# A change to a kernel

A Trainium2 kernel in raw Bass. Each change is traced through the code before it is run; then its result is given, and at the end why.

## The inputs

From the reference program:

~~~python
D_MODEL = 1024
BATCH = 1
SEQ = 512
DEPTH = 2
N_MIXERS = 2
N_RWKV_LAYERS = (DEPTH + N_MIXERS - 1) // N_MIXERS
N_DIFF_LAYERS = DEPTH // N_MIXERS
NORM_EPS = 1e-6
RW_HEAD = 64
RW_HEADS = D_MODEL // RW_HEAD
RW_WIDTH = RW_HEADS * RW_HEAD
RW_N_PROJ = 4
RW_N_MIX = 6
DECAY_LORA = max(32, int(round(1.8 * D_MODEL ** 0.5 / 32)) * 32)
ICLR_LORA = max(32, int(round(1.8 * D_MODEL ** 0.5 / 32)) * 32)
GN_EPS = 64e-5
DA_HEADS = 8
DA_QK_DIM = D_MODEL // DA_HEADS // 2
DA_V_DIM = 2 * DA_QK_DIM
DA_WIDTH = DA_HEADS * DA_V_DIM
DA_SUBLN_EPS = 1e-5
ROPE_THETA = 10000.0
Q_BLOCK = 128
PLE_DIM = 256
N_A_LAYERS = DEPTH // 2
N_B_LAYERS = DEPTH - N_A_LAYERS
CONV_WIDTH = 3
N_HEADS = 8
HEAD_DIM = 64
ATT_WIDTH = N_HEADS * HEAD_DIM
RMS_EPS = 1e-6
_drawn_inputs = setup_inputs
def setup_inputs(seed=0):
    out = dict(first_inputs(seed))
    for name, value in second_inputs(seed + 1).items():
        if name != "x":
            out[name + "_2"] = value
    return out
def setup_inputs(seed=0):
    import zlib
    import numpy as np
    out = dict(_drawn_inputs(seed))
    spreads = {}
    factors = {'rw_w1': 8.0,
     'rw_w2': 8.0,
     'rw_ln_b': 4.214,
     'da_lq1': 5.644,
     'da_lk1': 8.0,
     'da_lq2': 4.533,
     'da_lk2': 7.668,
     'pe_norm': 3.185,
     'norm_kv_2': 8.0,
     'norm_b_2': 7.831,
     'norm_f_2': 2.868}
    for name, (base, spread) in spreads.items():
        noise = np.random.default_rng([zlib.crc32(name.encode()), seed]).standard_normal(out[name].shape)
        drawn = base * np.exp(spread * noise) if base else spread * noise
        out[name] = __import__('jax').numpy.asarray(drawn.astype(out[name].dtype))
    for name, factor in factors.items():
        out[name] = (out[name] * factor).astype(out[name].dtype)
    return out
~~~

## The kernel

This version passes the check below. Parts that the changes do not touch are left out, as marked.

~~~python
import math
from contextlib import ExitStack
import numpy as np
import concourse.bass as bass
from concourse import mybir
P = 128
F32 = mybir.dt.float32
F32R = mybir.dt.float32r
ALU = mybir.AluOpType
ACT = mybir.ActivationFunctionType
AX = mybir.AxisListType
TOK = 512
DM = 1024
NT = DM // P
# ... lines 15 to 28 left out
(G_RW, MU_R, MU_K, MU_V, MU_G, MU_W, MU_A, W0, A0, K_K, K_A, R_K, LN_W, LN_B, G_DA,
# ... lines 30 to 41 left out
def constant_tables():
# ... lines 43 to 76 left out
    keep = np.ones((P, TOK), np.float32)
    keep[:, ::CH] = 0.0
    return {"consts": consts, "spread_heads": spread_heads, "spread_rows": spread_rows,
            "rope_table": np.ascontiguousarray(rope), "keep": keep}
RUN_PLE = ((0, 0), (34, 40))
RUN_K, RUN_R, RUN_V, RUN_GATE = (2, 8), (10, 16), (18, 24), (26, 32)
RUN_RWO, RUN_PE0 = (36, 48), (44, 56)
RUN_DA, RUN_DG = (52, 64), (76, 88)
RUN_DAO, RUN_PE1 = (84, 96), (92, 104)
RUN_CC, RUN_CX, RUN_CB, RUN_CG = (100, 112), (108, 120), (116, 128), (124, 136)
RUN_CO, RUN_SB, RUN_BO = (132, 144), (140, 152), (156, 168)
# ... lines 88 to 92 left out
A_K, A_R, A_V, A_GATE, A_RWO, A_PE0, A_DA, A_DAO, A_PE1, A_CONV, A_CO, A_KV, A_QG, A_BO = range(0, 14 * NT, NT)
# ... lines 94 to 98 left out
class Clock:
    def __init__(self, eng, sem):
        self.eng, self.sem, self.n, self.trip = eng, sem, 0, None
# ... lines 102 to 107 left out
    def step(self, ins):
        ins.then_inc(self.sem, 1)
        self.n += 1
        self.eng.wait_ge(self.sem, self.n if self.trip is None else self.trip * self.per + self.n)
# ... lines 112 to 120 left out
def row(buf, j):
    return buf[:, j, :] if isinstance(j, int) else buf[:, bass.ds(j, 1), :]
def emit(nc, ctx, a, out):
    base = (nc.sbuf_base + 31) // 32 * 32
    at = [0]
# ... lines 126 to 129 left out
    def resident(name, shape, dtype=F32):
        t = place(name, shape, dtype, at[0])
        at[0] += (int(np.prod(shape[1:])) * 4 + 31) // 32 * 32
        return t
    CST = resident("consts", [P, CONST_W])
    PRM = resident("params", [P, 256])
    STAT_KA = PRM[:, 216:216 + NT]
    NST = PRM[:, 224:224 + 2 * TT]
    G_TWO = PRM[:, 240:240 + NT]
# ... lines 139 to 143 left out
    a_at = at[0]
    AHI = resident("a_hi", [P, NT, TOK], F32R)
    ALO = resident("a_lo", [P, NT, TOK], F32R)
    x_at = at[0]
    XT = resident("x_t", [P, NT, TOK])
    RB = resident("rstd", [P, TOK])
    SQ = resident("squares", [P, 2, TOK])
    ACC = resident("sum_squares", [P, TOK])
    arena = at[0]
# ... lines 153 to 223 left out
    PS = ctx.enter_context(nc.psum_tensor("banks", [P, 8, TOK], F32))
    BANK = [PS[:, n, :] for n in range(8)]
    made = {}
    def sem(name):
        if name not in made:
            made[name] = ctx.enter_context(nc.semaphore(name))
        return made[name]
# ... lines 231 to 262 left out
    def prm(g, j=0):
        c = g * NT + j
        return PRM[:, c:c + 1] if isinstance(c, int) else PRM[:, bass.ds(c, 1)]
# ... lines 266 to 281 left out
    def _(sp):
# ... lines 283 to 316 left out
        sp.dma_start(KEEP[:, :], a["keep"]).then_inc(sem("tables_in"), 16)
# ... lines 318 to 337 left out
        sp.dma_start(D_XT.rearrange("j p t -> p j t"), XT[:, :, :]).then_inc(sem("x_spilled"), 16)
# ... lines 339 to 409 left out
        sp.dma_start(XT[:, :, :], D_XT.rearrange("j p t -> p j t")).then_inc(sem("x_spilled"), 16)
# ... lines 411 to 418 left out
        weights(a["pe_w_gate"][0], RUN_PE0[0], 1)
        sp.wait_ge(sem("act_ready"), A_RWO + NT)
# ... lines 421 to 425 left out
        weights(a["pe_w_gate"][0], RUN_PE0[0] + 4, 1, DM // 2)
# ... lines 427 to 434 left out
        weights(a["pe_w_gate"][1], RUN_PE1[0], 1)
        sp.wait_ge(sem("act_ready"), A_DAO + NT)
        sp.dma_start(PP[:, :, :], D_PLE[1].rearrange("j p t -> p j t")).then_inc(sem("pp_in"), 16)
        weights(a["pe_w_gate"][1], RUN_PE1[0] + 4, 1, DM // 2)
        win = a["w_in_a_2"][0]
        weights(win, RUN_CC[0], 2, 1 * DM)
# ... lines 441 to 459 left out
    def _(pool):
# ... lines 461 to 474 left out
        low, up = slice(0, CH), slice(CH, P)
        def place_kt(c):
            if c:
                pool.wait_ge(sem("w_mm"), c)
            for h, hp in enumerate((low, up)):
                pool.tensor_copy(XA[hp, :, h, :], KRX[hp, 0, :, chunk(c)]).then_inc(sem("kt_placed"), 1)
                pool.wait_ge(sem("kt_placed"), 2 * c + h + 1)
        def place_v(dst, n):
            for h, hp in enumerate((up, low)):
# ... lines 484 to 498 left out
        def scale_state(c):
            pool.wait_ge(sem("state_done"), 2 * c)
            for h, hp in enumerate((low, up)):
# ... lines 502 to 530 left out
    def _(pe):
        def split_product(dst, g_slot, block_at, k_act, first, last, buf=0):
            hi, lo = block_at(WHI[:, g_slot]), block_at(WLO[:, g_slot])
            a_hi, a_lo = ACTS[buf]
# ... lines 535 to 612 left out
        def rw_slot(s, middle=None):
            run, j = divmod(s, NT)
# ... lines 615 to 617 left out
            for k in range(NT):
                if j == 0:
                    pe.wait_ge(sem("act_ready"), A_K + NT * run + k + 1)
# ... lines 621 to 623 left out
                if k == 3 and middle is not None:
                    middle()
            last.then_inc(sem("mm_done"), 1)
        low, up = slice(0, CH), slice(CH, P)
        def lora_in(k):
            for n, (mix, rows_) in enumerate(((MIXW, low), (MIXA, up))):
# ... lines 630 to 632 left out
        def lora_out(j):
# ... lines 634 to 637 left out
            for n, rows_ in enumerate((low, up)):
# ... lines 639 to 672 left out
        def block_a(j):
# ... lines 674 to 676 left out
            for m in range(TT):
                o = slice(m * CH, (m + 1) * CH)
                for q, rows_ in enumerate((low, up)):
                    for h, hp in enumerate((low, up)):
# ... lines 681 to 740 left out
        def products(c, g):
# ... lines 742 to 745 left out
            for m4 in range(4):
                j, o = 4 * g + m4, slice(m4 * P, (m4 + 1) * P)
                kr = [KRX[hp, :, j, chunk(c)] for hp in (low, up)]
                for rows_, even, odd in ((low, 0, 1), (up, 1, 0)):
                    pe.matmul(xb[0][rows_, o], NKX[low, even, j, chunk(c)], kr[0], start=True, stop=True, skip_group_check=True)
# ... lines 751 to 758 left out
        def w_of(c):
# ... lines 760 to 764 left out
            for j in range(NT):
                for h, hp in enumerate((low, up)):
# ... lines 767 to 793 left out
        def u_of(c):
            pe.wait_ge(sem("corner_kept"), 4 * (c // 2) + 4)
            pe.wait_ge(sem("w_kept"), 2 * c + 2)
            for j in range(NT):
                for h, hp in enumerate((low, up)):
# ... lines 799 to 801 left out
        def s_of(c):
# ... lines 803 to 805 left out
            for j in range(NT):
                for h, hp in enumerate((low, up)):
# ... lines 808 to 810 left out
        def y_at(h, j):
            return YB[h][(low, up)[(h + j) % 2]][:, tile_cols(j)]
        def y_state(c):
# ... lines 814 to 818 left out
            for j in range(NT):
                for h, hp in enumerate((low, up)):
# ... lines 821 to 885 left out
        for n in range(2, 5):
            second_embedding(n)
        pe.wait_ge(sem("gn_rstd"), 2)
        def root_spread(j):
            head_spread(BANK[4 + j % 4], SPREADHR2, RKC2, j).then_inc(sem("gn_bcast"), 1)
        def bonus_add(j):
            pe.wait_ge(sem("gn_scaled"), j + 1)
            pe.matmul(BANK[4 + j % 4], IDENT, BVT[:, j, :], start=False, stop=True, skip_group_check=True
                      ).then_inc(sem("gn_bcast"), 1)
        for j in range(4):
            root_spread(j)
        second_embedding(5)
        second_embedding(6)
        bonus_add(2)
        second_embedding(7)
        def after_wait(k):
            if k < 4:
                root_spread(4 + k)
        def after_step(k):
            if k + 3 < NT:
                bonus_add(k + 3)
        def whole_slot(run, j, a0, buf, middle=None, ahead=None, behind=None):
            g, n = run[0] + j, run[1] + j
            low_ready(pe, g + 1)
            if run == RUN_DAO and j < 3:
                pe.wait_ge(sem("bank_free"), RUN_DAO[1] - (1 if j == 0 else 0))
            else:
                pe.wait_ge(sem("bank_free"), n - 3)
            if run == RUN_RWO and j < 4:
                pe.wait_ge(sem("ple_kept"), NT + (1, 5, 6, 4)[j])
            for k in range(NT):
                if j == 0:
                    pe.wait_ge(sem("act_ready"), a0 + k + 1)
                if ahead is not None:
                    ahead(k)
                last = split_product(BANK[j % 4], g % 2, lambda w, k=k: w[:, k, :], k, k == 0, k == NT - 1, buf)
                if behind is not None:
                    behind(k)
                if k == 2 and middle is not None:
                    middle()
# ... lines 926 to 934 stand in the diff
        g0, n0 = RUN_DA
        sums, spread = norm_rows(16, 6)
# ... lines 937 to 945 stand in the diff
                    pe.wait_ge(sem("bank_free"), n0 + i - (3 if i < 3 else 2))
                if i == 0:
                    pe.wait_ge(sem("act_ready"), A_DA + k + 1)
                m = split_product(BANK[i % 3], i % 2, lambda w, k=k: w[:, k, :], k, k == 0, k == NT - 1)
                if k == NT - 1:
                    m.then_inc(sem("mm_done"), 1)
        def scores(s):
            j, q = divmod(s, TT)
            if s == 0:
                pe.wait_ge(sem("rstd_kept"), 2)
                pe.wait_ge(sem("bank_free"), n0)
            else:
                pe.wait_ge(sem("exp_done"), 2 * s)
            pe.wait_ge(sem("rope_done"), 2 * j + 2)
            w = (q + 1) * P
            for comp in range(2):
                cp = slice(comp * CH, (comp + 1) * CH)
                m = pe.matmul(PS[:, 3 + comp, 0:w], DQT[cp, j, q * P:(q + 1) * P], DKT[cp, j, 0:w], start=True, stop=True)
            m.then_inc(sem("score_mm"), 1)
        def turn_v(j):
            pe.wait_ge(sem("v_staged"), j + 1)
            if j:
                pe.wait_ge(sem("att_turned"), 4 * j - 1)
            turn_four(BANK[5], [VSTAGE[:, j % 2, t * P:(t + 1) * P] for t in range(TT)]).then_inc(sem("v_mm"), 1)
        def turns(s):
            j, q = divmod(s, TT)
            pe.wait_ge(sem("att_done"), s + 1)
            if s >= 2:
                pe.wait_ge(sem("att_turned"), s - 1)
            pe.wait_ge(sem("v_turned"), j + 1)
            for t in range(q + 1):
                m = pe.transpose(BANK[5 + s % 2][:, t * P:(t + 1) * P], ATT[:, s % 2, t * P:(t + 1) * P], IDENT)
            m.then_inc(sem("turn_mm"), 1)
        def values(s):
            j, q = divmod(s, TT)
            pe.wait_ge(sem("att_turned"), s + 1)
            if q == 0 and j:
                pe.wait_ge(sem("head_out"), j)
            for t in range(q + 1):
                m = pe.matmul(BANK[7][:, q * P:(q + 1) * P], DV[:, t, j * P:(j + 1) * P], ATTT[:, s % 2, t * P:(t + 1) * P],
# ... lines 986 to 1029 left out
        run_of(RUN_PE1, A_PE1, 0, norm=norm_rows(24, 8))
        run_of(RUN_CC, A_CONV, 1, 4 * NT, norm=norm_rows(32, 11, True))
# ... lines 1032 to 1034 left out
        def sb_dense(first, last):
            for at in range(first, min(last, len(SB_SLOTS) * NT)):
                i, k = divmod(at, NT)
                if at == NT:
                    sums()
                if at == NT + 3:
# ... lines 1041 to 1047 left out
                if i < 2:
                    pe.wait_ge(sem("act_ready"), (A_KV, A_QG)[i] + k + 1)
# ... lines 1050 to 1093 left out
        for tick in range(SB_TICKS):
            at = 6 * tick
# ... lines 1096 to 1101 left out
            sb_dense(at, at + 2)
# ... lines 1103 to 1106 left out
            sb_dense(at + 2, at + 4)
            if 6 <= tick < SB_STEPS + 6:
                turn_weights(tick - 6, 1)
            sb_dense(at + 4, at + 6)
        g0, n0 = RUN_BO
        pe.wait_ge(sem("bank_free"), n0)
# ... lines 1113 to 1120 left out
        for u in range(4):
            low_ready(pe, g0 + u + 1)
            for m2 in range(2):
                j = 2 * u + m2
                if j >= 4:
                    pe.wait_ge(sem("bank_free"), n0 + j - 3)
                for k in range(HT4):
                    if j == 0:
                        pe.wait_ge(sem("act_ready"), A_BO + k + 1)
# ... lines 1130 to 1140 left out
        pe.wait_ge(sem("bank_free"), n0 + 5)
# ... lines 1142 to 1144 left out
    def _(act):
        def hi(g, trip=0):
# ... lines 1147 to 1149 left out
            act.activation(WHI[:, g % 2], WRAW[:, g % 4], ACT.Copy).then_inc(sem("hi_done"), 1)
        def keep_tile(j):
            act.wait_ge(sem("x_turned"), j + 1)
            act.activation(XT[:, j, :], BANK[j % 6], ACT.Copy).then_inc(sem("xt_kept"), 1)
# ... lines 1154 to 1162 left out
        def keep_rstd(dst, n, src):
            act.wait_ge(sem("norm_spread"), n)
            act.activation(dst, src, ACT.Copy).then_inc(sem("rstd_kept"), 1)
        for g, name in ((G_RW, "rw_norm"), (W0, "rw_w0"), (A0, "rw_a0"), (K_K, "rw_k_k"), (K_A, "rw_k_a"),
                        (LN_W, "rw_ln_w"), (LN_B, "rw_ln_b"), (G_DA, "da_norm")):
# ... lines 1168 to 1172 left out
        own = Clock(act, sem("act_chain"))
# ... lines 1174 to 1180 left out
        def keep_ple(n):
# ... lines 1182 to 1184 left out
            act.activation(PLEOUT[:, n % 4, :], BANK[n % 4], ACT.Copy).then_inc(sem("ple_kept"), 1)
        def split_mix(run, k, src):
            n = run * NT + k
            if run:
                if k < NT - 1:
                    act.wait_ge(sem("a_free"), (run - 1) * (NT - 1) + k + 1)
                else:
                    act.wait_ge(sem("mm_done"), RUN_K[1] + run * NT)
            act.wait_ge(sem("mix_done"), n + 1)
            act.activation(AHI[:, k, :], src, ACT.Copy).then_inc(sem("hi_act"), 1)
# ... lines 1195 to 1198 left out
        def split_p(t):
            act.wait_ge(sem("rows_turned"), t + 2)
            dst = AHI2[:, 4 + t, :] if t < 2 else P1S[:, 0, t - 2, :]
            act.activation(dst, BANK[2 + t], ACT.Copy).then_inc(sem("p_hi"), 1)
        def own_key(k):
# ... lines 1204 to 1207 left out
            else:
                act.wait_ge(sem("act_ready"), A_K + k - 2)
# ... lines 1210 to 1231 left out
        def keep_k(j):
            act.wait_ge(sem("mm_done"), RUN_K[1] + j + 1)
            act.activation(KRX[:, 0, j, :], BANK[j % 4], ACT.Copy)
            if j >= 4:
                act.wait_ge(sem("kk_mm"), 1)
            act.activation(TMP[:, j % 4, :], BANK[j % 4], ACT.Square, scale=prm(K_K, j)).then_inc(sem("kk_squared"), 1)
        def sigmoids(j):
# ... lines 1239 to 1241 left out
            act.activation(SIG[:, j % 2, :], BANK[4], ACT.Sigmoid, bias=prm(W0, j)).then_inc(sem("sig_done"), 1)
            act.activation(NKX[:, 0, j, :], BANK[5], ACT.Sigmoid, bias=prm(A0, j)).then_inc(sem("sig_done"), 1)
        for j in range(NT):
# ... lines 1245 to 1253 left out
            if j == 0:
                act.wait_ge(sem("tables_in"), 64)
                act.activation(SPREADHR[:, :, :], SPREADH[:, :, :], ACT.Copy)
            if j >= 4:
                if j == 4:
                    act.wait_ge(sem("lora_mm"), NT)
                    act.activation(LT[0:CH, :], BANK[6][0:CH, :], ACT.Tanh).then_inc(sem("lora_act"), 1)
                    act.activation(LT[CH:P, :], BANK[6][CH:P, :], ACT.Copy).then_inc(sem("lora_act"), 1)
# ... lines 1262 to 1290 left out
        def k_factor(j):
            if j:
                act.wait_ge(sem("el_done"), j)
            act.activation(RB[:, :], NKX[:, 0, j, :], ACT.Identity, bias=STAT_KA[:, j:j + 1], scale=prm(K_A, j)
                           ).then_inc(sem("k_factor"), 1)
        def keep_a(j):
# ... lines 1297 to 1299 left out
            act.activation(SQ[:, j % 2, :].rearrange("p (h e) -> p h e", h=2), PS[:, 4:6, 0:TT * CH], ACT.Copy
# ... lines 1301 to 1317 left out
        def keep_v(j):
# ... lines 1319 to 1325 left out
            act.activation(TMP[:, j % 2, :], BANK[j % 4], ACT.Copy).then_inc(sem("v_kept"), 1)
        low, up = slice(0, CH), slice(CH, P)
        def stack_v(j):
# ... lines 1329 to 1331 left out
            for q, rows_ in enumerate((low, up)):
                for h, dst in enumerate((up, low)):
                    act.activation(to[dst, q], src[rows_, :, h, :], ACT.Copy).then_inc(sem("v_stacked"), 1)
# ... lines 1335 to 1375 left out
        def keep(dst, src, done):
            act.activation(dst, src, ACT.Copy).then_inc(sem(done), 1)
        def keep_rows(c, g):
# ... lines 1379 to 1384 left out
            keep(dst[:, :, 0, :], src[:, :, 0, :], "rows_kept")
            keep(dst[low, :, 1, :], src[up, :, 1, :], "rows_kept")
            keep(dst[up, :, 1, :], src[low, :, 1, :], "rows_kept")
        def keep_first_corner(pair, h):
            act.wait_ge(sem("corner_mm"), 2 * pair + 1)
            keep(TRT[block_rows(h, 1)].rearrange("p n j t -> p (n j t)"), BANK[4 - h][block_rows(h, 1)], "corner_kept")
        def keep_second_corner(pair, h):
            act.wait_ge(sem("corner_mm"), 2 * pair + 2)
            dst = TRI0[block_rows(h, 0)] if pair == 0 else TRI1[block_rows(h, 0), 2 * pair - 2:2 * pair]
            keep(dst[:, :, :, BL:CH], BANK[4 - h][block_rows(h, 0)].rearrange("p (n j t) -> p n j t", j=NT, t=BL), "corner_kept")
        def keep_y(c):
            act.wait_ge(sem("yx_mm"), c + 1)
            for h, done in enumerate(("y_even", "y_odd")):
                for par in range(2):
                    src = BANK[6 + h][(low, up)[(h + par) % 2]].rearrange("p (j e t) -> p e j t", e=2, t=CH)
                    keep(YT[(low, up)[h], par::2, c * CH:(c + 1) * CH], src[:, par], done)
# ... lines 1401 to 1403 left out
        for c in range(NC):
            act.wait_ge(sem("w_mm"), c + 1)
            keep(WX[low], BANK[3][low], "w_kept")
            if c == 0:
                keep_second_corner(0, 0)
            else:
                keep_y(c - 1)
            act.wait_ge(sem("u_mm"), c + 1)
            if c == 0:
                act.wait_ge(sem("v_placed"), 4)
            keep(UV[low, :, 0, :], BANK[4][low], "u_kept")
            pair = (c + 1) // 2 if c % 2 and c + 1 < NC else 0
            if c + 2 < NC:
                keep_rows(c + 1, 0)
            if pair:
                for h in range(2):
                    keep_first_corner(pair, h)
            if c + 2 < NC:
                keep_rows(c + 1, 1)
            if pair:
                for h in range(2):
                    keep_second_corner(pair, h)
            if c in (4, 6):
                hi(RUN_PLE[1][0] + (c - 4) // 2)
        keep_y(NC - 1)
        for j in range(NT):
            act.wait_ge(sem("gn_center"), j + 1)
            act.activation(GSQ[:, j, :], gn_bank(j), ACT.Square).then_inc(sem("gn_squared"), 1)
        act.wait_ge(sem("gn_in"), 32)
        act.activation(SPREADHR2[:, :, :], SPREADH2[:, :, :], ACT.Copy)
        act.wait_ge(sem("gn_mm"), 2)
        own.step(act.activation(RK2[:, :], BANK[6], ACT.Ln, bias=eps(1), scale=1.0 / CH))
        own.step(act.activation(RK2[:, :], RK2[:, :], ACT.Exp, scale=-0.5))
        act.activation(RKS2[:, :], RK2[:, :], ACT.Identity, scale=SIGN).then_inc(sem("gn_rstd"), 1)
        def split(buf, k, src, scale=None):
            if scale is None:
                m = act.activation(ACTS[buf][0][:, k, :], src, ACT.Copy)
            else:
                m = act.activation(ACTS[buf][0][:, k, :], src, ACT.Identity, scale=scale)
            m.then_inc(sem("hi_act"), 1)
        def square_tile(n, src):
# ... lines 1445 to 1460 stand in the diff
                act.wait_ge(sem(f"ple_out{n % 4}"), 48)
            act.activation(P1OUT[:, n % 4, :], BANK[SECOND_BANKS[n]], ACT.Copy).then_inc(sem("ple_kept"), 1)
        keep_second(2)
        keep_second(3)
        hi(RUN_RWO[0])
        keep_second(4)
        for k in range(NT):
            if k < 2:
                act.wait_ge(sem("gn_done"), k + 1)
            else:
                act.wait_ge(sem("gn_bcast"), (5, 7, 9, 11, 13, 14)[k - 2])
            split(0, k, BANK[4 + k % 4])
            if k < 3:
                keep_second(5 + k)
            if k == 4:
                hi(RUN_RWO[0] + 1)
        act.preload_act_table_set("sqrt_and_others")
        for j in range(NT):
            if j:
                hi(RUN_RWO[0] + j + 1)
            act.wait_ge(sem("bank_free"), RUN_RWO[1] + j + 1)
            split(1, j, XT[:, j, :], prm(G_PE0, j))
            square_tile(j, XT[:, j, :])
        hi(RUN_PE0[0] + 1)
# ... lines 1485 to 1491 stand in the diff
        g0, n0 = RUN_DA
        def rotate(n):
            j, which = divmod(n, 2)
            act.wait_ge(sem("mm_done"), n0 + 3 * j + which + 1)
            if n >= 2:
                act.wait_ge(sem("rope_done"), n)
            for q in range(2 if n == 1 else 4):
                m = act.activation(rotated_tile(n)[32 * (q ^ 1):32 * (q ^ 1) + 32, :],
                                   BANK[(3 * j + which) % 3][32 * q:32 * q + 32, :], ACT.Copy)
            m.then_inc(sem("rotated"), 1)
        rotate(0)
        keep_rstd(RB[:, :], 3, BANK[4])
        act.wait_ge(sem("da_in"), 96)
        act.activation(SPREADR[:, :, :], SPREAD[:, :, :], ACT.Copy)
        act.wait_ge(sem("lambda_sums"), 2)
        act.activation(STAT[:, 2, 2:4], STAT[:, 2, 0:2], ACT.Exp).then_inc(sem("lambda_sums"), 1)
        def keep_v(j):
            act.wait_ge(sem("v_mm"), j + 1)
            act.activation(DV[:, :, j * P:(j + 1) * P], BANK[5].rearrange("p (t d) -> p t d", t=TT), ACT.Copy
                           ).then_inc(sem("v_turned"), 1)
        def exps(s):
            w = (s % TT + 1) * P
            act.wait_ge(sem("neg_max"), s + 1)
            for comp in range(2):
                act.activation(ES[:, s % 2, comp, 0:w], PS[:, 3 + comp, 0:w], ACT.Exp,
                               bias=STAT[:, s % 2, 2 + comp:3 + comp], scale=QK_SCALE,
                               accum_out=STAT[:, s % 2, 4 + comp:5 + comp]).then_inc(sem("exp_done"), 1)
        def keep_att(s):
            w = (s % TT + 1) * P
            act.wait_ge(sem("turn_mm"), s + 1)
            if s >= 2:
                act.wait_ge(sem("value_mm"), s - 1)
            act.activation(ATTT[:, s % 2, 0:w], BANK[5 + s % 2][:, 0:w], ACT.Copy).then_inc(sem("att_turned"), 1)
        for tick in range(DA_STEPS + 4):
            p, q = divmod(tick, 4)
            if q == 0 and p:
                hi(g0 + 3 * p + 1)
            if tick >= 4:
                exps(tick - 4)
# ... lines 1531 to 1547 left out
            act.activation(DGT[:, j, :], DGT[:, j, :], ACT.Silu).then_inc(sem("dg_done"), 1)
        def split_sub(k):
            act.wait_ge(sem("sub_done"), k + 1)
            split(1, k, DQT[:, k, :])
        hi(g0 + 28)
        keep_att(DA_STEPS - 1)
        for j in range(4):
            sub_square(j)
        for j in range(3):
            d_gate(j)
        hi(g0 + 29)
        for j in range(4, NT):
            sub_square(j)
        d_gate(3)
        hi(g0 + 30)
        act.wait_ge(sem("sub_mm"), 2)
        act.activation(RK8[:, :], BANK[3], ACT.Sqrt, bias=eps(2), scale=1.0 / P).then_inc(sem("sub_rstd"), 1)
        d_gate(4)
        act.wait_ge(sem("sub_rstd"), 2)
        act.activation(RK8H[:, :], RK8[:, :], ACT.Copy).then_inc(sem("sub_rstd"), 1)
        hi(g0 + 31)
        d_gate(5)
        hi(g0 + 32)
        for k in range(4):
            split_sub(k)
        d_gate(6)
        for k in range(4, 6):
            split_sub(k)
        d_gate(7)
        hi(g0 + 33)
        for k in range(6, NT):
            split_sub(k)
        act.preload_act_table_set("sqrt_and_others")
        for j in range(NT):
            if j:
                hi(RUN_DAO[0] + j + 1)
            act.wait_ge(sem("bank_free"), RUN_DAO[1] + j + 1)
            split(0, j, XT[:, j, :], prm(G_PE1, j))
            square_tile(16 + j, XT[:, j, :])
        hi(RUN_PE1[0] + 1)
# ... lines 1588 to 1594 stand in the diff
        keep_rstd(RB[:, :], 6, BANK[4])
        for u in range(3 * NT):
            hi(RUN_CC[0] + u + 2)
        for j in range(NT):
            hi(RUN_CG[0] + j + 2)
            act.wait_ge(sem("gate_scaled"), 2 * NT + j + 1)
            act.activation(BANK[j % 4], BANK[j % 4], ACT.Silu).then_inc(sem("cg_done"), 1)
            act.wait_ge(sem("conv_done"), j + 1)
            split(0, j, CV[:, j, :])
        act.preload_act_table_set("sqrt_and_others")
        for j in range(NT):
            hi(RUN_CO[0] + j + 2)
            act.wait_ge(sem("bank_free"), RUN_CO[1] + j + 1)
            split(1, j, XT[:, j, :], prm(G_KV, j))
            square_tile(32 + j, XT[:, j, :])
        g0, n0 = RUN_SB
        def split_qg(k):
            split(0, k, XT[:, k, :], prm(G_B, k))
        for k in range(6):
            split_qg(k)
        hi(g0 + 2)
        for k in range(6, NT):
            split_qg(k)
        rows_root(6, TT)
        keep_rstd(RB[:, :], 7, BANK[4])
        act.preload_act_table_set("natural_log_exp_and_others")
        def weights_of(s):
            w = (sb_step(s)[1] + 1) * P
            act.wait_ge(sem("z_free"), s + 1)
            if s >= 2:
                act.wait_ge(sem("wturn_mm"), 2 * s - 2)
            act.activation(SATT[:, s % 2, :, 0:w], SSUF[:, s % 2, :, 0:w], ACT.Exp).then_inc(sem("weights_done"), 1)
        def keep_weights(s):
            w = (sb_step(s)[1] + 1) * P
            act.wait_ge(sem("wturn_mm"), 2 * s + 1)
            act.activation(SATTT[:, s % 2, 0, 0:w], BANK[6][:, 0:w], ACT.Copy).then_inc(sem("weights_turned"), 1)
        def keep_sv(j):
            act.wait_ge(sem("sv_mm"), j + 1)
            act.activation(SV[:, :, j * P:(j + 1) * P], BANK[6].rearrange("p (t d) -> p t d", t=TT), ACT.Copy
                           ).then_inc(sem("sv_turned"), 1)
        def gate_of(j):
            act.wait_ge(sem("bank_free"), n0 + 12 + j + 1)
            act.activation(SGT[:, j, :], SGT[:, j, :], ACT.Silu).then_inc(sem("sg_done"), 1)
        def split_pair(k):
            act.wait_ge(sem("pair_gated"), k + 1)
            split(1, k, SQT[:, k, :])
# ... lines 1641 to 1678 left out
        n0 = RUN_BO[1]
        for j in range(NT):
            act.wait_ge(sem("bank_free"), n0 + j + 1)
# ... lines 1682 to 1685 left out
            act.activation(SQ[:, j % 2, :], XT[:, j, :], ACT.Square).then_inc(sem("sq_done"), 1)
            if j >= 4:
                act.wait_ge(sem("final_mm"), j - 3)
            act.activation(FT[:, j % 4, :], XT[:, j, :], ACT.Identity, scale=prm(G_LAST, j)).then_inc(sem("final_scaled"), 1)
            if j == 2:
                hi(RUN_BO[0] + 3)
            if j == 5:
                act.wait_ge(sem("final_mm"), 4)
                for t in range(TT):
                    act.activation(OROWS[:, t, 0:TOK], BANK[4 + t], ACT.Copy).then_inc(sem("rows_out"), 1)
# ... lines 1696 to 1699 left out
        for t in range(TT):
            act.activation(OROWS[:, t, TOK:DM], BANK[4 + t], ACT.Copy, scale=NST[:, t:t + 1]).then_inc(sem("rows_out"), 1)
    @block.vector
    def _(dve):
        own = Clock(dve, sem("dve_chain"))
# ... lines 1705 to 1707 left out
        def keep_tile(j):
            dve.wait_ge(sem("x_turned"), j + 1)
            dve.tensor_copy(XT[:, j, :], BANK[j]).then_inc(sem("xt_done"), 1)
# ... lines 1711 to 1728 left out
        def mixed(dst, mu, k):
            return stt(out=dst, in0=DX[:, k, :], scalar=prm(mu, k), in1=H[:, k, 1:TOK + 1], op0=ALU.mult, op1=ALU.add)
        def lo_mix(run, k, src):
            dve.wait_ge(sem("hi_act"), A_K + run * NT + k + 1)
            tt(ALO[:, k, :], src, AHI[:, k, :].bitcast(F32), ALU.subtract).then_inc(sem("act_ready"), 1)
        def normalized(j):
            dve.wait_ge(sem("xt_kept" if j in ACT_TILES else "xt_done"), (ACT_TILES if j in ACT_TILES else DVE_TILES).index(j) + 1)
            stt(out=H[:, j, 1:TOK + 1], in0=XT[:, j, :], scalar=prm(G_RW, j), in1=BANK[7], op0=ALU.mult, op1=ALU.mult
                ).then_inc(sem("h_done"), 1)
        def shifted_part(dst, mu, k, parts):
            dve.wait_ge(sem("own_part"), parts)
            return stt(out=dst, in0=H[:, k, 0:TOK], scalar=prm(mu, k), in1=dst, op0=ALU.mult, op1=ALU.add)
# ... lines 1741 to 1795 left out
        def elements(j):
# ... lines 1797 to 1799 left out
            stt(out=T1, in0=K_, scalar=prm(K_K, j), in1=BANK[6], op0=ALU.mult, op1=ALU.mult
# ... lines 1801 to 1815 left out
        def bonus_mul(j):
            dve.wait_ge(sem("r_kept"), j + 1)
            dve.wait_ge(sem("el_done"), j + 1)
            stt(out=bonus_product(j), in0=KRX[:, 1, j, :], scalar=prm(R_K, j), in1=NKX[:, 1, j, :], op0=ALU.mult, op1=ALU.mult
# ... lines 1820 to 1903 left out
        low, up = slice(0, CH), slice(CH, P)
# ... lines 1905 to 1908 left out
        def keep_strict(c, g):
            dve.wait_ge(sem("x_mm"), 2 * c + g + 1)
            for h, other in enumerate((up, low)):
# ... lines 1912 to 1918 left out
        def next_state(c):
            dve.wait_ge(sem("s_mm"), c + 1)
            for h, hp in enumerate((low, up)):
# ... lines 1922 to 1928 left out
        def keep(dst, src, done):
            dve.tensor_copy(dst, src).then_inc(sem(done), 1)
# ... lines 1931 to 1933 left out
        keep(TRT[block_rows(1, 1)].rearrange("p n j t -> p (n j t)"), BANK[3][block_rows(1, 1)], "corner_kept")
        for g in range(2):
            keep_incl(0, g)
        for c in range(NC):
            dve.wait_ge(sem("w_mm"), c + 1)
            keep(WX[up], tiles(BANK[4][up]), "w_kept")
            if c == 0:
                dve.wait_ge(sem("corner_mm"), 2)
                keep(TRI0[block_rows(1, 0), :, :, BL:CH],
# ... lines 1943 to 1949 left out
            keep(UV[up, :, 1, :], tiles(BANK[3][up]), "u_kept")
# ... lines 1951 to 1957 left out
        def gated_bonus(j):
            own.step(stt(out=BVT[:, j, :], in0=BVT[:, j, :], scalar=prm(LN_B, j), in1=GT[:, j, :], op0=ALU.add, op1=ALU.mult))
        for j in range(NT):
            dve.wait_ge(sem("gn_squared"), j + 1)
            stt(out=YT[:, j, :], in0=gn_bank(j), scalar=prm(LN_W, j), in1=GT[:, j, :], op0=ALU.mult, op1=ALU.mult
# ... lines 1963 to 1965 left out
            tt(BANK[4 + j % 4], YT[:, j, :], BANK[4 + j % 4], ALU.mult).then_inc(sem("gn_scaled"), 1)
        def gn_add(j):
            dve.wait_ge(sem("gn_scaled"), j + 1)
            tt(BANK[4 + j % 4], BANK[4 + j % 4], BVT[:, j, :], ALU.add).then_inc(sem("gn_done"), 1)
        dve.wait_ge(sem("gn_in"), 32)
        for j in range(4):
            gated_bonus(j)
        dve.wait_ge(sem("gn_rstd"), 1)
        stt(out=RKC2[:, :], in0=RK2[:, :], scalar=IS_LOW, in1=RKS2[:, :].bitcast(F32), op0=ALU.mult, op1=ALU.add
            ).then_inc(sem("gn_rstd"), 1)
        def split_lo(a0, buf, k, src, scale=None):
            dve.wait_ge(sem("hi_act"), a0 + k + 1)
            a_hi, a_lo = ACTS[buf]
            if scale is None:
                m = tt(a_lo[:, k, :], src, a_hi[:, k, :].bitcast(F32), ALU.subtract)
            else:
                m = stt(out=a_lo[:, k, :], in0=src, scalar=scale, in1=a_hi[:, k, :].bitcast(F32),
                        op0=ALU.mult, op1=ALU.subtract)
            m.then_inc(sem("act_ready"), 1)
        def residual_tile(run, j):
            got(run[1] + j)
            tt(XT[:, j, :], XT[:, j, :], BANK[j % 4], ALU.add).then_inc(sem("bank_free"), 1)
        def sum_square(n, first):
            dve.wait_ge(sem("sq_done"), n + 1)
            if first:
                m = dve.tensor_copy(ACC[:, :], BANK[5 + n % 2])
            else:
                dve.wait_ge(sem("acc_done"), n)
                m = tt(ACC[:, :], ACC[:, :], BANK[5 + n % 2], ALU.add)
            m.then_inc(sem("acc_done"), 1)
        def sum_both(j):
            n = 24 + j
            dve.wait_ge(sem("sq_done"), n + 1)
            sq = BANK[5 + n % 2]
            if j == 0:
                dve.tensor_copy(ACC[:, :], sq)
                ts(ACC2[:, :], sq, G_SQ[:, 0:1], None, ALU.mult).then_inc(sem("acc_done"), 1)
            else:
                dve.wait_ge(sem("acc_done"), n)
# ... lines 2005 to 2022 stand in the diff
        gn_add(0)
        gn_add(1)
        for k in range(NT):
            if k + 2 < NT:
                gn_scale(k + 2)
            if k + 5 < NT:
                gated_bonus(k + 5)
            split_lo(A_RWO, 0, k, BANK[4 + k % 4])
        dve.wait_ge(sem("x_spilled"), 32)
        for n in range(4):
            dve.wait_ge(sem(f"ple_out{n}"), 64)
        for j in range(NT):
            residual_tile(RUN_RWO, j)
            split_lo(A_PE0, 1, j, XT[:, j, :], prm(G_PE0, j))
# ... lines 2037 to 2048 stand in the diff
            own.step(tt(LQ[:, 2 * n, :], LQ[:, 2 * n, :], LQ[:, 2 * n + 1, :], ALU.mult))
            dve.tensor_reduce(LAM[:, n:n + 1], LQ[:, 2 * n, :], AX.X, ALU.add).then_inc(sem("lambda_sums"), 1)
        rows_rstd(5, TT)
        dve.wait_ge(sem("rstd_kept"), 2)
        for n in range(2):
            own.step(tt(ROPE[:, n, :], ROPE[:, n, :], RB[:, :], ALU.mult))
        n0 = RUN_DA[1]
        def rope(n):
            j, which = divmod(n, 2)
            if n == 1:
                got(n0 + 1)
                dve.wait_ge(sem("rope_done"), 1)
                for q in (2, 3):
                    own.step(dve.tensor_copy(rotated_tile(1)[32 * (q ^ 1):32 * (q ^ 1) + 32, :], BANK[1][32 * q:32 * q + 32, :]))
                dve.wait_ge(sem("rotated"), 2)
                tt(RTMP[:, 1, :], BANK[1], ROPE[:, 0, :], ALU.mult).then_inc(sem("bank_free"), 1)
                own.step(tt(RTMP[:, 2, :], rotated_tile(1), ROPE[:, 1, :], ALU.mult))
                tt(DKT[:, 0, :], RTMP[:, 1, :], RTMP[:, 2, :], ALU.add).then_inc(sem("rope_done"), 1)
                return
            dve.wait_ge(sem("rotated"), n + 1)
            tt(RTMP[:, 1, :], BANK[(3 * j + which) % 3], ROPE[:, 0, :], ALU.mult).then_inc(sem("bank_free"), 1)
            own.step(tt(RTMP[:, 2, :], RTMP[:, 0, :], ROPE[:, 1, :], ALU.mult))
            tt((DQT, DKT)[which][:, j, :], RTMP[:, 1, :], RTMP[:, 2, :], ALU.add).then_inc(sem("rope_done"), 1)
        for n in range(2):
            rope(n)
        dve.wait_ge(sem("lambda_sums"), 3)
        own.step(tt(LAM[:, 4:5], LAM[:, 3:4], LAM[:, 2:3], ALU.subtract))
        own.step(ts(LAM[:, 7:8], LAM[:, 4:5], -LAMBDA_INIT, None, ALU.add))
        own.step(dve.memset(LAM[:, 6:7], 1.0))
        def stage_v(j):
            got(n0 + 3 * j + 2)
            if j >= 2:
                dve.wait_ge(sem("v_mm"), j - 1)
            tt(VSTAGE[:, j % 2, :], BANK[(3 * j + 2) % 3], RB[:, :], ALU.mult).then_inc(sem("v_staged"), 1)
            dve.wait_ge(sem("v_staged"), j + 1)
            dve.sem_inc(sem("bank_free"), 1)
        def raw_gate(j):
            i = 3 * NT + j
            got(n0 + i)
# ... lines 2088 to 2140 left out
        def lo_sub(k):
            split_lo(A_DAO, 1, k, DQT[:, k, :])
        own.step(ts(SUBG, PRM[:, SUBLN * NT:SUBLN * NT + 1], 1.0 - LAMBDA_INIT, None, ALU.mult))
        raw_gate(2)
        gate_first(0)
        gate_first(1)
        raw_gate(3)
        head_out(NT - 1)
        gate_first(2)
        raw_gate(4)
        gate_first(3)
        dve.wait_ge(sem("sub_rstd"), 1)
        dve.reciprocal(RK8[:, :], RK8[:, :]).then_inc(sem("sub_rstd"), 1)
        gate_first(4)
        dve.wait_ge(sem("sub_rstd"), 3)
        tt(RK8L[:, :], RK8[:, :], RK8H[:, :].bitcast(F32), ALU.subtract).then_inc(sem("sub_rstd"), 1)
        raw_gate(5)
        for j in range(4):
            scale_last(j)
        gate_first(5)
        raw_gate(6)
        for k in range(3):
            lo_sub(k)
        for j in range(4, 6):
            scale_last(j)
        for j in range(6, NT):
            scale_first(j)
        lo_sub(3)
        gate_last(6)
        raw_gate(7)
        lo_sub(4)
        gate_last(7)
        for k in range(5, NT):
            lo_sub(k)
        g_first, g_conv = (PRM[:, g * NT:(g + 1) * NT] for g in (G_FIRST, G_CONV))
        own.step(tt(G_SQ, g_first, g_first, ALU.mult))
        own.step(tt(G_TWO, g_first, g_conv, ALU.mult))
        for j in range(NT):
            residual_tile(RUN_DAO, j)
            split_lo(A_PE1, 0, j, XT[:, j, :], prm(G_PE1, j))
# ... lines 2181 to 2192 stand in the diff
        stt(out=NST[:, TT:2 * TT], in0=BANK[7][:, 0:TT], scalar=1.0 / DM, in1=NST[:, TT:2 * TT], op0=ALU.mult, op1=ALU.add
            ).then_inc(sem("norm_stat"), 1)
        rows_rstd(10, 2 * TT)
        own.step(dve.memset(CU[:, :, 0:2], 0.0))
        dve.wait_ge(sem("rstd_kept"), 4)
        for j in range(NT):
            got(RUN_CC[1] + j)
            tt(CU[:, j, 2:TOK + 2], BANK[j % 4], RB2[:, :], ALU.mult).then_inc(sem("bank_free"), 1)
            if j == 0:
                dve.wait_ge(sem("rstd_kept"), 5)
            own.step(stt(out=XT[:, j, :], in0=XT[:, j, :], scalar=prm(G_FIRST, j), in1=RB[:, :], op0=ALU.mult, op1=ALU.mult))
        for j in range(NT):
            b, y = BANK[j % 4], CV[:, j, :]
            def tap(n, j=j):
                return CU[:, j, n:n + TOK]
            got(RUN_CX[1] + j)
            dve.wait_ge(sem("bank_free"), RUN_CC[1] + j + 1)
            own.step(tt(b, b, RB2[:, :], ALU.mult))
            tt(tap(2), tap(2), b, ALU.mult).then_inc(sem("bank_free"), 1)
            dve.wait_ge(sem("bank_free"), RUN_CX[1] + j + 1)
            own.step(ts(y, tap(2), prm(CONV2, j), None, ALU.mult))
            own.step(stt(out=y, in0=tap(1), scalar=prm(CONV1, j), in1=y, op0=ALU.mult, op1=ALU.add))
            own.step(stt(out=y, in0=tap(0), scalar=prm(CONV0, j), in1=y, op0=ALU.mult, op1=ALU.add))
        for j in range(NT):
            b, y = BANK[j % 4], CV[:, j, :]
            got(RUN_CB[1] + j)
            own.step(tt(b, b, RB2[:, :], ALU.mult))
            tt(y, y, b, ALU.mult).then_inc(sem("bank_free"), 1)
        for j in range(NT):
            b, y = BANK[j % 4], CV[:, j, :]
            got(RUN_CG[1] + j)
            tt(b, b, RB2[:, :], ALU.mult).then_inc(sem("gate_scaled"), 1)
            if j:
                split_lo(A_CO, 0, j - 1, CV[:, j - 1, :])
            dve.wait_ge(sem("cg_done"), j + 1)
            dve.wait_ge(sem("bank_free"), RUN_CB[1] + j + 1)
            tt(y, y, b, ALU.mult).then_inc(sem("conv_done"), 1)
            dve.wait_ge(sem("conv_done"), j + 1)
            dve.sem_inc(sem("bank_free"), 1)
        split_lo(A_CO, 0, NT - 1, CV[:, NT - 1, :])
        for j in range(NT):
            residual_tile(RUN_CO, j)
            split_lo(A_KV, 1, j, XT[:, j, :], prm(G_KV, j))
            sum_square(32 + j, j == 0)
        n0 = RUN_SB[1]
        def lo_qg(k):
            split_lo(A_QG, 0, k, XT[:, k, :], prm(G_B, k))
        def keep_slot(i):
            kind, j = SB_SLOTS[i]
            got(n0 + i)
# ... lines 2243 to 2351 left out
~~~

## The check

Each version is built for the chip and then run in the instruction-level simulator with its race detector on. The run must end, and the outputs must be finite and agree with the reference within bounds. A version can fail by a data race, a semaphore race, a deadlock, NaN or inf, wrong values, a read of memory that it has not written, or a refusal by the build. The simulator fills memory that was never written with NaN and refuses most reads of bytes that still belong to an earlier tile.

## Change 1, to the kernel above

~~~diff
--- before.py
+++ after.py
@@ -926,9 +926,11 @@
             last.then_inc(sem("mm_done"), 1)
         def run_of(run, a0, buf, tiles=NT, norm=None, first=0):
             for j in range(first, tiles):
-                if norm is not None and j == 1:
+                if norm is not None and j == 1 and run != RUN_CC:
                     norm[0]()
-                whole_slot(run, j, a0, buf, norm[1] if norm is not None and j == 1 else None)
+                if j == 2 and run == RUN_CC:
+                    norm[1]()
+                whole_slot(run, j, a0, buf, norm[run != RUN_CC] if norm is not None and j == 1 else None)
         whole_slot(RUN_RWO, 0, A_RWO, 0, None, after_wait, after_step)
         run_of(RUN_RWO, A_RWO, 0, first=1)
         run_of(RUN_PE0, A_PE0, 1, norm=norm_rows(8, 4))
@@ -937,9 +939,9 @@
         def da_dense(first, last):
             for at in range(first, last):
                 i, k = divmod(at, NT)
-                if at == NT:
+                if at == NT + 2:
                     sums()
-                if at == NT + 3:
+                if at == NT + 5:
                     spread()
                 if k == 0:
                     low_ready(pe, g0 + i + 1)
@@ -1445,16 +1447,19 @@
             if n >= 2:
                 act.wait_ge(sem("acc_done"), n - 1)
             act.activation(BANK[5 + n % 2], src, ACT.Square).then_inc(sem("sq_done"), 1)
-        def embed(run, load, n0, buf, gain):
+        def embed(run, load, n0, buf, a0, gain):
+            def keep(j):
+                act.wait_ge(sem("act_ready"), a0 + j + 1)
+                own.step(act.activation(XT[:, j, :], BANK[j % 4], ACT.Copy))
+                square_tile(n0 + j, XT[:, j, :])
             for j in range(NT):
                 act.wait_ge(sem("gate_scaled"), NT * load + j + 1)
                 act.activation(BANK[j % 4], BANK[j % 4], ACT.Sigmoid).then_inc(sem("ple_gate"), 1)
                 if j:
                     hi(run[0] + j + 2)
                 act.wait_ge(sem("embedded"), NT * load + j + 1)
-                own.step(act.activation(XT[:, j, :], BANK[j % 4], ACT.Copy))
-                split(buf, j, XT[:, j, :], gain(j))
-                square_tile(n0 + j, XT[:, j, :])
+                split(buf, j, BANK[j % 4], gain(j))
+                keep(j)
         def keep_second(n):
             act.wait_ge(sem("mm_done"), RUN_PLE[1][1] + n + 1)
             if n >= 4:
@@ -1485,7 +1490,7 @@
         rows_root(2, TT)
         hi(RUN_PE0[0] + 2)
         keep_rstd(RB[:, :], 2, BANK[4])
-        embed(RUN_PE0, 0, 8, 0, lambda j: prm(G_DA, j))
+        embed(RUN_PE0, 0, 8, 0, A_DA, lambda j: prm(G_DA, j))
         act.preload_act_table_set("sqrt_and_others")
         rows_root(3, TT)
         hi(RUN_DA[0] + 2)
@@ -1588,7 +1593,7 @@
         rows_root(4, TT)
         hi(RUN_PE1[0] + 2)
         keep_rstd(RB[:, :], 4, BANK[4])
-        embed(RUN_PE1, 1, 24, 1, lambda j: G_TWO[:, j:j + 1])
+        embed(RUN_PE1, 1, 24, 1, A_CONV, lambda j: G_TWO[:, j:j + 1])
         act.preload_act_table_set("sqrt_and_others")
         rows_root(5, 2 * TT)
         keep_rstd(RB2[:, :], 5, BANK[7])
@@ -2005,18 +2010,19 @@
                 tt(ACC[:, :], ACC[:, :], sq, ALU.add)
                 stt(out=ACC2[:, :], in0=sq, scalar=G_SQ[:, j:j + 1], in1=ACC2[:, :], op0=ALU.mult, op1=ALU.add
                     ).then_inc(sem("acc_done"), 1)
-        def embed(run, load, finish):
+        def embed(run, load, low, squares):
             dve.wait_ge(sem("pp_in"), 16 * (load + 1))
             for j in range(NT):
                 b = BANK[j % 4]
                 got(run[1] + j)
                 tt(b, b, RB[:, :], ALU.mult).then_inc(sem("gate_scaled"), 1)
                 if j:
-                    finish(j - 1)
+                    squares(j - 1)
                 dve.wait_ge(sem("ple_gate"), NT * load + j + 1)
                 own.step(tt(b, b, PP[:, j, :], ALU.mult))
                 tt(b, b, XT[:, j, :], ALU.add).then_inc(sem("embedded"), 1)
-            finish(NT - 1)
+                low(j)
+            squares(NT - 1)
         gated_bonus(4)
         gn_scale(0)
         gn_scale(1)
@@ -2037,12 +2043,13 @@
             sum_square(j, j == 0)
         rows_rstd(3, TT)
         dve.wait_ge(sem("rstd_kept"), 1)
-        def finish_first(j):
+        def low_first(j):
             split_lo(A_DA, 0, j, BANK[j % 4], prm(G_DA, j))
+        def squares_first(j):
             sum_square(8 + j, j == 0)
             dve.wait_ge(sem("acc_done"), 8 + j + 1)
             dve.sem_inc(sem("bank_free"), 1)
-        embed(RUN_PE0, 0, finish_first)
+        embed(RUN_PE0, 0, low_first, squares_first)
         dve.wait_ge(sem("da_in"), 96)
         LAM = STAT[:, 2, :]
         for n in range(2):
@@ -2181,12 +2188,13 @@
             sum_square(16 + j, j == 0)
         rows_rstd(7, TT)
         dve.wait_ge(sem("rstd_kept"), 3)
-        def finish_second(j):
+        def low_second(j):
             split_lo(A_CONV, 1, j, BANK[j % 4], G_TWO[:, j:j + 1])
+        def squares_second(j):
             sum_both(j)
             dve.wait_ge(sem("acc_done"), 24 + j + 1)
             dve.sem_inc(sem("bank_free"), 1)
-        embed(RUN_PE1, 1, finish_second)
+        embed(RUN_PE1, 1, low_second, squares_second)
         dve.wait_ge(sem("norm_mm"), 5)
         own.step(ts(NST[:, 0:TT], BANK[4][:, 0:TT], 1.0 / DM, NORM_EPS, ALU.mult, ALU.add))
         own.step(ts(NST[:, TT:2 * TT], NST[:, 0:TT], NORM_EPS, None, ALU.mult))
~~~

### Trace

1. Hunks in diff order.
   - `run_of`: only `RUN_CC` changes. Its `norm[0]` (sums) moves into slot 1's `middle`, and `norm[1]` (spread) moves before slot 2.
   - `da_dense`: sums move from `at == NT` to `NT + 2`, and spread from `NT + 3` to `NT + 5`.
   - ACT `embed`: gains `a0`. `split` now reads `BANK[j % 4]`, then `keep(j)` waits `act_ready`, copies the bank to `XT` and squares it.
   - Two ACT calls pass `A_DA` and `A_CONV`.
   - DVE `embed`: `finish(j - 1)` becomes `squares(j - 1)` in the same place. `low(j)` follows the `embedded` add, and `squares(NT - 1)` comes after the loop.
   - The two `finish` functions are split into `low_*` and `squares_*`, which touch `ALO`, `ACC`/`ACC2`, `acc_done` and `bank_free`.

2. `run_of` indexing. For `RUN_PE0`, `run != RUN_CC` is True. `norm[0]()` runs before slot 1 and `norm[True]` is `norm[1]`, as before. For `RUN_CC`, slot 1 gets `norm[False]`, the sums, called at `k == 2`, and `norm[1]()` runs once at `j == 2`. Each function is called once, sums first.

3. Can the CC spread be too late? After its `embed`, ACT runs `rows_root(5, 2 * TT)` and two `keep_rstd`, and only then `hi(RUN_CC[0] + u + 2)`, starting at weight slot 102. So PE must issue sums and spread using weight slots 100 and 101 only. ACT's `embed` for `RUN_PE1 = (92, 104)` issues `hi(92 + j + 2)` for j = 1..7, that is 95..101. Slot 1 is g = 101 and its high part is issued inside `embed`. Spread stands before slot 2's `low_ready(pe, 103)`, so no cycle forms there. Bank gates: slot 0 (n = 112) needs `bank_free` 109, slot 1 needs 110. PE1's j = 4 and j = 5 supply them, independently of the norm.

4. DVE on that path: after `squares(7)` it waits `norm_mm` 5, then uses BANK 4 and 7, and reaches `got(RUN_CC[1])` only after `rstd_kept` 4. PE slots 0 and 1 need none of DVE's CC evacuations. The sums go between groups of an open accumulation in BANK 1. `first_mm` clears bits only in its own bank and quadrants (the Trainium skill, PSUM page), and the consumers read the sums from BANK 4 and 7. The body of `norm_rows` is left out, but its call is the same and only its place moves.

5. `da_dense`: at = 10 is i = 1, k = 2, and at = 13 is i = 1, k = 5. Does anything before at = 13 need the norm? Slot i = 1 needs `low_ready(54)`, the low part of weight slot 53. ACT's embed for run 44 issues `hi` 47..53, so 53 comes before `rows_root(3)`. `hi(54)` stands after it, but is needed only at at = 16. Its `bank_free` gate is 64 + 1 - 3 = 62, given by PE0's j = 5. `scores(0)` needs `rope_done` 2, hence slot 1 complete at at = 15, so a legal caller has issued spread at 13 before it. The calls to `da_dense` are left out. The loop visits every `at`, so no trigger is skipped unless a call range omits it.

6. Embed, first trip j = 0, PE0.
   - DVE: `got(56)`, bank 0 times RB, `gate_scaled` 1.
   - ACT: sigmoid, `ple_gate` 1.
   - DVE: mult by PP with `own.step`, add XT, `embedded` 1. Then `low(0)` waits `hi_act` 49.
   - ACT: waits `embedded` 1, splits from bank 0, `hi_act` 49, then waits `act_ready` 49.
   - DVE: low part, `act_ready` 49.
   - ACT: copy to XT with `own.step`, then the square for n = 8 waits `acc_done` 7 and goes to BANK 5.
   
   `A_DA` is 48, so the counts agree.

7. Middle trip j = 3. DVE scales bank 3, then `squares(2)` waits `sq_done` 11, produced by ACT's `keep(2)`, whose `act_ready` 51 came from `low(2)` in trip 2. ACT's square for n = 10 waits `acc_done` 9, from `squares(0)` in DVE trip 1, already issued. For j = 3, n = 11 needs `acc_done` 10, from `squares(1)` in trip 2. Last trip: `low(7)` releases `keep(7)`. Its square n = 15 needs `acc_done` 14, from `squares(5)` in trip 6, and `squares(7)` follows the loop. No circular wait.

8. Can ACT and DVE touch one PSUM bank together? The Trainium skill's PSUM page counts even two reads on one bank and quadrant as a collision. On bank j%4, ACT's split starts after `embedded` completes. DVE's low read starts after `hi_act` completes, and ACT's XT copy starts after `act_ready` completes. The three are strictly serial. While ACT copies bank j, DVE may scale bank (j + 1)%4, which differs. Square banks alternate: ACT on BANK 5 + n%2 waits for DVE's sum n - 2, while DVE reads n - 1 in the other bank.

9. Does PE get the bank too early? `squares_first(j)` waits `acc_done` 9 + j before `sem_inc(bank_free)`. That sum followed `sq_done`, which follows ACT's copy (`own.step`) and, through `act_ready`, the DVE low read. So every reader of bank j is finished. PE slot j + 4 of PE0 waits n - 3 = 57 + j, exactly that increment. For the second load `acc_done` 25 + j has the same chain. The final DA slots 64, 65 and 66 need 61, 62 and 63, freeing banks 0, 1 and 2.

10. Same-engine hazards. DVE writes bank j in the add, then reads it in `low`. The wait on `hi_act` comes from an ACT instruction gated by `embedded`, the add's completion. XT[j] is read by that add and overwritten by ACT only after it. The square reads XT after `own.step`. `ACC` updates still wait `acc_done` n.

11. What did the old order imply that is now lost? Previously `hi_act` and `act_ready` implied XT[j] was copied, and now they do not. Who reads XT on their strength? PE reads only the hi/lo tiles under `act_ready`. DVE's next XT uses, in `residual_tile(RUN_DAO, j)` and the CC scaling, lie behind `sq_done` for every tile. The printed SP waits use `A_RWO + NT` and `A_DAO + NT`, neither from an embed. Other SP and Pool lines are left out.

12. Operands and names. ACT may read fp32 PSUM with a pointer scale, and DVE's `stt` has one PSUM tensor input with `AHI` in SBUF. Source and gain match the hi and lo sides, so hi + lo equals bank times gain. XT is a plain copy of the same fp32 bank. `G_TWO` is written on DVE with `own.step` before the DAO residuals and reaches ACT through later DVE increments such as `bank_free`. The parameter `low` and inner `keep` shadow outer names only inside `embed`; neither `split_lo` nor `split` takes them from there.

13. Buffers. `A_DA` fills buffer 0, last used by RWO, whose slots DVE waited for in `residual_tile`. `A_CONV` fills buffer 1, last used by DAO, likewise. `low(j)` runs one trip earlier than before, still after both.

14. Weighing: no fault follows from the printed lines. The riskiest new access is ACT's second read of `BANK[j % 4]` beside DVE's low read. It is closed by `act.wait_ge(sem("act_ready"), a0 + j + 1)`, and PE's reuse by the `acc_done` wait before `bank_free`. The remaining doubt lies in left-out waits and `norm_rows`. The forecast is a pass.

Verdict before the run: it passes the check (chance of passing: 91 in 100).

### Result

The version passed the check. It also gave the right result on a Trainium2 chip.

## Why change 1 passed

A near version failed with a data race:

~~~text
PsumBankConflict: PSUM bank conflict (core 0): DVE READ(banks) and the earlier Activation READ(banks) both use PSUM bank 0, partitions 0-31, and nothing orders them: the earlier instruction is Activation instruction #416 and engine DVE is only synchronized with Activation instructions through #415.
Prior Instruction I-8985 : ACT Activation out=[dt.float32@b_x_t_56_set:[[4096, 128], [1, 512]]] in=[dt.float32@banks_set:[[4096, 128], [1, 512]], 0, 1, 0] func=ActivationFunctionType.Copy  update:S[act_chain]++1
[cut]
~~~

From that version to this one (the hunks that bear on the fault; 2 others are left out):

~~~diff
--- before.py
+++ after.py
@@ -1446,5 +1448,9 @@
                 act.wait_ge(sem("acc_done"), n - 1)
             act.activation(BANK[5 + n % 2], src, ACT.Square).then_inc(sem("sq_done"), 1)
-        def embed(run, load, n0, buf, gain):
+        def embed(run, load, n0, buf, a0, gain):
+            def keep(j):
+                act.wait_ge(sem("act_ready"), a0 + j + 1)
+                own.step(act.activation(XT[:, j, :], BANK[j % 4], ACT.Copy))
+                square_tile(n0 + j, XT[:, j, :])
             for j in range(NT):
                 act.wait_ge(sem("gate_scaled"), NT * load + j + 1)
@@ -1454,6 +1460,5 @@
                 act.wait_ge(sem("embedded"), NT * load + j + 1)
                 split(buf, j, BANK[j % 4], gain(j))
-                own.step(act.activation(XT[:, j, :], BANK[j % 4], ACT.Copy))
-                square_tile(n0 + j, XT[:, j, :])
+                keep(j)
         def keep_second(n):
             act.wait_ge(sem("mm_done"), RUN_PLE[1][1] + n + 1)
@@ -1486,5 +1491,5 @@
         hi(RUN_PE0[0] + 2)
         keep_rstd(RB[:, :], 2, BANK[4])
-        embed(RUN_PE0, 0, 8, 0, lambda j: prm(G_DA, j))
+        embed(RUN_PE0, 0, 8, 0, A_DA, lambda j: prm(G_DA, j))
         act.preload_act_table_set("sqrt_and_others")
         rows_root(3, TT)
@@ -1589,5 +1594,5 @@
         hi(RUN_PE1[0] + 2)
         keep_rstd(RB[:, :], 4, BANK[4])
-        embed(RUN_PE1, 1, 24, 1, lambda j: G_TWO[:, j:j + 1])
+        embed(RUN_PE1, 1, 24, 1, A_CONV, lambda j: G_TWO[:, j:j + 1])
         act.preload_act_table_set("sqrt_and_others")
         rows_root(5, 2 * TT)
@@ -2013,11 +2018,9 @@
                 tt(b, b, RB[:, :], ALU.mult).then_inc(sem("gate_scaled"), 1)
                 if j:
-                    low(j - 1)
+                    squares(j - 1)
                 dve.wait_ge(sem("ple_gate"), NT * load + j + 1)
                 own.step(tt(b, b, PP[:, j, :], ALU.mult))
                 tt(b, b, XT[:, j, :], ALU.add).then_inc(sem("embedded"), 1)
-                if j:
-                    squares(j - 1)
-            low(NT - 1)
+                low(j)
             squares(NT - 1)
         gated_bonus(4)
~~~

The weak place is `BANK[j % 4]` after the `embedded` increment, since three reads of it follow: ACT's `split`, DVE's `low(j)` and ACT's copy to `XT`. `split_lo` waits on `hi_act`, so DVE follows the split. In `keep(j)`, `act.wait_ge(sem("act_ready"), a0 + j + 1)` holds the copy until DVE's read is complete. For j = 0 of the first load both counts are 49, with `A_DA` = 48.

The near version issued that copy directly after the split, with no wait. DVE's low read then waited only for the split's `hi_act`. The message fits: Activation #416 is a Copy from `banks` to `x_t` that updates `act_chain`, and DVE is synchronized only through #415, likely the split. Both reads use bank 0, partitions 0-31. The DVE instruction is not named; it is likely the `split_lo` read.

The rule is in the message and on the Trainium skill's PSUM page: two engines may not use one bank and quadrant together, even for two reads.

The new wait makes no cycle, because `low(j)` now stands in trip j, ahead of `squares(j)` in trip j + 1, which needs ACT's square from `keep(j)`. `bank_free` follows `acc_done`, so PE comes after all three reads.

The trace in hindsight. The forecast was right. Step 8 decided it, naming the three reads of the bank and the read-against-read collision; step 14 named the closing `act_ready` wait. Step 9 is false in "The final DA slots 64, 65 and 66": with `RUN_DA` = (52, 64) these are the first three slots of that run. Their gates 61, 62 and 63 recount correctly. Steps 4 and 5 leaned on the left-out body of `norm_rows` and the left-out `da_dense` calls, and step 11 on left-out SP and Pool lines. The pass settles those doubts for this schedule in the simulator, and the chip result was right too. The near version on a chip: not run.

To carry over. When a change makes a second engine read a PSUM bank and quadrant that the first engine reads again later, check that every pair of reads there by the two engines is ordered by a wait, and that the added wait's producer is issued before its own engine blocks on that consumer.
